# A change to a kernel

A Trainium2 kernel in raw Bass. Each change is traced through the code before it is run; then its result is given, and at the end why.

## The inputs

From the reference program:

~~~python
D_MODEL = 1024
BATCH = 1
SEQ = 256
DEPTH = 2
MEM_LEN = 256
XA_HEADS = 4
XA_HEAD_DIM = D_MODEL // XA_HEADS
D_FF = 256 * ((8 * D_MODEL // 3 + 255) // 256)
BRANCH_W = D_MODEL // 2
S5_GROUP = 16
S5_GROUPS = BRANCH_W // S5_GROUP
S5_STATE = 64
LRU_HEADS = 8
LRU_HEAD_DIM = BRANCH_W // LRU_HEADS
LRU_CONV = 4
LRU_C = 8.0
RW_HEAD_DIM = 64
RW_HEADS = BRANCH_W // RW_HEAD_DIM
RW_DECAY_RANK = 64
RW_A_RANK = 64
RW_GATE_RANK = 128
RW_COLS = 3 * BRANCH_W + RW_DECAY_RANK + RW_A_RANK + RW_GATE_RANK
N_BRANCH = 3
IN_COLS = BRANCH_W + 2 * BRANCH_W + RW_COLS + N_BRANCH * D_MODEL
IN_SPLITS = [BRANCH_W, 2 * BRANCH_W, 3 * BRANCH_W, 3 * BRANCH_W + RW_COLS]
RW_SPLITS = [BRANCH_W, 2 * BRANCH_W, 3 * BRANCH_W, 3 * BRANCH_W + RW_DECAY_RANK,
             3 * BRANCH_W + RW_DECAY_RANK + RW_A_RANK]
ALPHA = (2 * DEPTH) ** 0.25
BETA = (8 * DEPTH) ** -0.25
LN_EPS = 1e-5
RW_GN_EPS = 64e-5
kernel_name = "hybrid_s5_rglru_rwkv7_deepnorm_trunk"
~~~

The reference program's inputs, by name, type and shape:

~~~text
x: float32 [1, 256, 1024]
mem: float32 [1, 256, 1024]
ffn1_wg: float32 [2, 1024, 2816]
ffn1_wu: float32 [2, 1024, 2816]
ffn1_wd: float32 [2, 2816, 1024]
ln1_g: float32 [2, 1024]
ln1_b: float32 [2, 1024]
w_in: float32 [2, 1024, 6400]
s5_lam_re: float32 [2, 32, 64]
s5_lam_im: float32 [2, 32, 64]
s5_log_dt: float32 [2, 32]
s5_b_re: float32 [2, 32, 64, 16]
s5_b_im: float32 [2, 32, 64, 16]
s5_c_re: float32 [2, 32, 16, 64]
s5_c_im: float32 [2, 32, 16, 64]
s5_d: float32 [2, 512]
s5_glu_w1: float32 [2, 512, 1024]
s5_glu_w2: float32 [2, 512, 1024]
lru_conv_w: float32 [2, 4, 512]
lru_conv_b: float32 [2, 512]
lru_wa: float32 [2, 8, 64, 64]
lru_ba: float32 [2, 512]
lru_wx: float32 [2, 8, 64, 64]
lru_bx: float32 [2, 512]
lru_lambda: float32 [2, 512]
lru_w_out: float32 [2, 512, 1024]
rw_mu: float32 [2, 1792]
rw_w0: float32 [2, 512]
rw_w_up: float32 [2, 64, 512]
rw_a0: float32 [2, 512]
rw_a_up: float32 [2, 64, 512]
rw_g_up: float32 [2, 128, 512]
rw_k_k: float32 [2, 512]
rw_k_a: float32 [2, 512]
rw_r_k: float32 [2, 8, 64]
rw_ln_g: float32 [2, 512]
rw_ln_b: float32 [2, 512]
rw_w_out: float32 [2, 512, 1024]
mix_w_out: float32 [2, 1024, 1024]
ln2_g: float32 [2, 1024]
ln2_b: float32 [2, 1024]
xa_wq: float32 [2, 1024, 1024]
xa_wkv: float32 [2, 1024, 2048]
xa_wo: float32 [2, 1024, 1024]
ln3_g: float32 [2, 1024]
ln3_b: float32 [2, 1024]
ffn2_wg: float32 [2, 1024, 2816]
ffn2_wu: float32 [2, 1024, 2816]
ffn2_wd: float32 [2, 2816, 1024]
ln4_g: float32 [2, 1024]
ln4_b: float32 [2, 1024]
~~~

## The kernel

This version passes the check below. Parts that the changes do not touch are left out, as marked.

~~~python
from contextlib import ExitStack
import concourse.bass as bass
import numpy as np
from concourse import mybir
ALU = mybir.AluOpType
ACT = mybir.ActivationFunctionType
AX = mybir.AxisListType
F32 = mybir.dt.float32
F32R = mybir.dt.float32r
P = 128
D = 1024
T = 256
M = 256
L = 2
F = 2816
W = 512
NF = F // P
ND = D // P
NW = W // P
NT = T // P
# ... lines 21 to 29 left out
ALPHA = (2 * L) ** 0.25
# ... lines 31 to 33 left out
SPLIT = 3
PIECE = 1024
# ... lines 36 to 46 left out
ROWS_B = [(f"ln{n}_{x}", ND) for n in range(4) for x in "gb"]
CONST = [("ident", P), ("heads", P), ("maskG", P), ("strictT", C), ("off1T", C)] + \
# ... lines 49 to 51 left out
    at, where = start, {}
# ... lines 53 to 56 left out
CCOL, NCONST = columns(CONST)
PCOL_A, NA = columns(ROWS_A)
PCOL_B, NB = columns(ROWS_B, P)
def constants():
# ... lines 61 to 66 left out
    put("ident", p == j)
# ... lines 68 to 80 left out
    put("cols", np.array([np.pi / 2, 1e-12, GN_EPS, -0.5, LN_EPS / ALPHA ** 2, 1.0, 0.0, 0.0], np.float32)[None, :])
    return c
def ffn_items(i):
    out = []
    for j in range(NF // 2):
# ... lines 86 to 92 left out
    return out + [(f"d{i}", NF // 2 - 1)]
def plan():
# ... lines 95 to 98 left out
    mid += [("mix", j) for j in range(4)] + [("v", 2), ("v", 3)]
    zs = [zs[0], ("k0", 0)] + zs[1:6] + [("s5o", 0)] + zs[6:8] + [("s5o", 1)] + zs[8:10] + [("s5o", 2)] + zs[10:] + [("s5o", 3)]
    out = ffn_items(0) + [("bT", 0)] + zs + mid + [("q", j) for j in range(4)] + [("attn", h) for h in range(XH)]
    return out + [("wo", j) for j in range(4)] + ffn_items(1)
BANKS_OF = {"rowsT": 1, "memT": 4, "cT": 2, "bT": 4, "k0": 1, "s5o": 1, "g0": 2, "u0": 2, "g1": 2, "u1": 2, "z": 1, "gate": 1, "w1": 2, "w2": 2,
            "lru": 2, "rw": 2, "k": 1, "v": 1, "q": 1, "attn": 1}
NOT_WEIGHTS = ("attn", "rowsT", "cT", "bT", "k0", "s5o", "memT")
PLAN = plan()
WIDE = ("g0", "u0", "g1", "u1")
PIECES = [(kind, j, m) for kind, j in PLAN if kind not in NOT_WEIGHTS for m in range(2)]
# ... lines 109 to 120 stand in the diff
ROTA = [(x, b) for x in PLAN for b in range(BANKS_OF.get(x[0], 0))]
ROTA_AT = {x: n for n, x in enumerate(ROTA)}
ZORD = [x[1] for x in PLAN if x[0] == "z"]
def trunk(nc, io, consts, out):
    with ExitStack() as ctx:
# ... lines 126 to 136 left out
        def sem(name, n=None):
            s = nc.alloc_semaphore(name)
            per_layer[s.name] = n
            return s
        def at(s, n):
            return s, layer[0] * per_layer[s.name] + n
        raw, raw_at = sb("ring_raw", RAW * PIECE)
        ring_lo = nc.alloc_sbuf_tensor_at("ring_lo", [P, RAW * PIECE], F32R, offset=raw_at)
        ring_hi, _ = sb("ring_hi", SPLIT * PIECE, F32R)
        xtok_t, _ = sb("x_tok", NT * D)
        xT_t, _ = sb("xT", 2 * ND * T, F32R)
# ... lines 148 to 151 left out
        cst, _ = sb("constants", (NCONST + 7) // 8 * 8)
        pcol, _ = sb("param_columns", 2 * P)
        small, _ = sb("small", 512)
        wgate, _ = sb("lru_gate_weights", 2 * NW * P)
        ups, _ = sb("up_weights", 2 * W)
        bT, _ = sb("s5_b", 2 * NW * P)
        cT, _ = sb("s5_c", 2 * NW * P)
# ... lines 159 to 175 left out
        ident = const("ident")
# ... lines 177 to 180 left out
        xT = [view(xT_t, i * ND * T, ND, T) for i in range(2)]
# ... lines 182 to 241 left out
        xf = view(work, 6144, ND, T)
# ... lines 243 to 275 left out
        banks = [ctx.enter_context(nc.psum_tensor(f"bank{b}", [P, 512], F32)) for b in range(4)]
        upper = ctx.enter_context(nc.psum_tensor("banks4to7", [P, 2048], F32))
# ... lines 278 to 284 left out
        def rota(kind, j, b=0):
            return ROTA_AT[((kind, j), b)] % 4
# ... lines 287 to 297 left out
        s_piece = sem("piece_multiplied", len(PIECES))
        s_hi = sem("weights_hi")
# ... lines 300 to 306 stand in the diff
        s_oh = sem("o_hi", 4)
        s_par = sem("parameters_loaded", 16 * N_PAR_DMA)
# ... lines 309 to 313 left out
        s_sum = sem("ffn_halves_added", 4 * NF)
        s_silu = sem("silu_done", NF)
        s_h = sem("hidden_done", NF)
# ... lines 317 to 321 left out
        s_xha = sem("xT_hi_from_act", 8)
        s_xhd = sem("xT_hi_from_dve", 8)
        s_lnx = sem("ln_normalised_dve", 4)
        s_zuh = sem("zu_rounded", 1)
# ... lines 326 to 333 stand in the diff
        s_p2 = sem("prep_act", 6)
        s_p3 = sem("prep_pool", 6)
# ... lines 336 to 431 left out
        def released(item, b):
            kind, j = item
            if kind in WIDE:
                return s_sum, sum_count(kind, j, b)
            if kind == "rowsT":
                return s_pcol, 1
            if kind == "cT":
                return s_bce, b + 1
            if kind == "bT":
                return s_bce, 2 + b + 1
            if kind == "k0":
                return s_bce, 7
            if kind == "s5o":
                return s_y5d, j + 1
            if kind == "memT":
                return s_memTl, b + 1
            if kind == "z":
                return s_z, ZORD.index(j) + 1
            if kind == "gate":
                return s_gact, j + 1
            if kind == "w2":
                return s_glu, 2 * j + b + 1
            if kind == "w1":
                return s_m, 2 * j + b + 1
            if kind == "lru":
                return s_m, 4 + 2 * j + b + 1
            if kind == "rw":
                return s_m, 8 + 2 * j + b + 1
            if kind == "k":
                return s_kv, j + 1
            if kind == "v":
                return s_kv, 4 + j + 1
            if kind == "q":
                return s_q, j + 1
            if kind == "attn":
                return s_oe, j + 1
            raise KeyError(kind)
# ... lines 469 to 486 left out
        def number(kind, j, m, l=None):
# ... lines 488 to 496 left out
        def split_index(kind, j, m=1, ahead=0, l=None, further=True):
# ... lines 498 to 509 left out
            def mark(self, ins, s):
                ins.then_inc(s, 1)
                self.n[s.name] = self.n.get(s.name, 0) + 1
                return self.n[s.name]
            def then(self, ins, s=None):
                s = s or self.chain
                self.eng.wait_ge(s, self.mark(ins, s))
# ... lines 517 to 558 left out
        def _(sp):
# ... lines 560 to 562 left out
            def piece(l, n):
# ... lines 564 to 569 left out
            for l in range(L):
                if l == 0:
                    for n in range(RAW):
                        piece(0, n)
                    sp.wait_ge(s_zero, 1)
                    matrices = parameter_matrices(0)
                    for n in range(RAW, len(PIECES)):
                        piece(0, n)
# ... lines 578 to 581 left out
                else:
                    params = parameter_rows(l) + parameter_matrices(l)
                    for n in range(len(PIECES)):
                        piece(l, n)
                        for dst, src, s in params[4 * n:4 * n + 4]:
                            sp.dma_start(dst, src).then_inc(s, 16)
            for i, (t, c0, n) in enumerate(LAST_PARTS):
# ... lines 589 to 592 left out
        def _(pe):
            mm = nc.tensor.matmul
            def claim(kind, j, b=0):
                r = ROTA_AT[((kind, j), b)]
                if r >= 4:
                    pe.wait_ge(*at(*released(*ROTA[r - 4])))
                elif layer[0]:
                    s, v = released(*max((x for x in ROTA if ROTA_AT[x] % 4 == r), key=ROTA_AT.get))
                    pe.wait_ge(*at(s, v - per_layer[s.name]))
                return banks[r % 4]
            def take(kind, j, m):
# ... lines 604 to 606 left out
                _, nk, cols = source(0, kind, j, m)
                return [slot(ring_hi, SPLIT_AT[n] % SPLIT, nk, cols), slot(ring_lo, n % RAW, nk, cols)]
            def mm3(o, a, b, first, last, **kw):
                mm(o, a[0], b[0], start=first, stop=False, **kw)
                mm(o, a[0], b[1], start=False, stop=False, **kw)
                return mm(o, a[1], b[0], start=False, stop=last, **kw)
            def half_chunk(kind, j, m, src, ready=None):
                if (kind, j) in PLAIN:
                    n = number(kind, j, m)
                    loaded(pe, n)
                    w, o = slot(raw, n % RAW, NW, 256), claim(kind, j, m)
# ... lines 618 to 621 left out
                elif kind in SQUARE:
                    o, w = claim(kind, j, m), take(kind, j, m)
# ... lines 624 to 627 left out
                elif kind in WIDE:
                    n, o = number(kind, j, m), claim(kind, j, m)
# ... lines 630 to 638 left out
                else:
                    if m == 0:
                        claim(kind, j)
                    o = banks[rota(kind, j)]
                    w = take(kind, j, m)
                    for i, k in enumerate(range(ND) if kind == "k" else (4, 5, 0, 1, 6, 7, 2, 3)):
                        if ready is not None and i % 2 == 0:
# ... lines 646 to 649 left out
            def first_chunk(kind, j, n):
                order, wide = (4, 5, 6, 7, 0, 1, 2, 3), kind in WIDE
                ws, os = [], []
                for m in range(2):
                    if wide or m == 0:
                        o = claim(kind, j, m)
                    os.append((o[:, 0:T], o[:, T:2 * T]) if wide else (o[:, m * T:(m + 1) * T],) * 2)
                    ws.append(take(kind, j, m))
                    for i, k in enumerate(order):
                        if m == 0 and i % 2 == 0:
                            if k < 4:
                                pe.wait_ge(*at(s_xha, 2 * n + k // 2 + 1))
                            else:
                                pe.wait_ge(*at(s_xhd, 2 * n + k // 2 - 1))
                        for w in ws[m]:
                            mm(os[m][0], w[:, k, :], xT[0][:, k, :], start=((wide or m == 0) and i == 0 and w is ws[m][0]),
                               stop=(wide and i == ND - 1 and w is ws[m][1]), skip_group_check=True)
# ... lines 667 to 676 stand in the diff
            def program_start(kind, j):
                order = (4, 5, 6, 7, 0, 1, 2, 3)
                pieces = [number(kind, j, m) for m in range(2)]
                his = [slot(ring_hi, SPLIT_AT[n] % SPLIT, ND, P) for n in pieces]
                os = [claim(kind, j, m) for m in range(2)]
                for m in range(2):
                    pe.wait_ge(s_hi, SPLIT_AT[pieces[m]] + 1)
                    for i, k in enumerate(order):
                        if m == 0 and i % 2 == 0:
                            pe.wait_ge(s_preA if k < 4 else s_preD, k // 2 % 2 + 1)
                        mm(os[m][:, 0:T], his[m][:, k, :], xT[0][:, k, :], start=(i == 0), stop=False,
                           skip_group_check=True)
                for m in range(2):
                    for i, k in enumerate(order):
                        if m == 0 and i % 2 == 0:
                            pe.wait_ge(s_preX, i // 2 + 1)
                        mm(os[m][:, T:2 * T], his[m][:, k, :], xT[1][:, k, :], start=False, stop=(i == ND - 1),
                           skip_group_check=True)
                for m in range(2):
                    lo = take(kind, j, m)[1]
                    for i, k in enumerate(order):
                        last = mm(os[m][:, 0:T], lo[:, k, :], xT[0][:, k, :], start=False, stop=(i == ND - 1),
# ... lines 699 to 703 left out
            def token_piece(kind, j, m, src, first):
                w = take(kind, j, m)
                for t in range(NT):
                    for h in range(2):
                        last = mm3(banks[4 + 2 * t + h][:, :], [x[:, held(kind, j) + m, t * P:(t + 1) * P] for x in src],
                                   [x[:, 0, 512 * h:512 * (h + 1)] for x in w], first and m == 0, False)
                last.then_inc(s_piece, 1)
            def by_token(kind, j, src, first, last_chunk):
                if last_chunk:
                    return token_last(kind, j, src)
                for m in range(2):
                    token_piece(kind, j, m, src, first)
            def token_last(kind, j, src):
                ws = [take(kind, j, m) for m in range(2)]
                for t in range(NT):
                    for h in range(2):
                        for m, w in enumerate(ws):
# ... lines 721 to 726 left out
            def ffn(i):
                for kind, j in ffn_items(i):
                    if kind[0] in "gu":
                        if kind == "g0" and j == 0 and layer[0] == 0:
# ... lines 731 to 733 left out
                        else:
                            by_channel(kind, j, xT)
                    elif kind == "cT":
                        turn_bc("cT", (0, 1))
                    elif kind == "rowsT":
                        o = claim("rowsT", 0)
# ... lines 740 to 742 left out
                        nc.tensor.transpose(o[:, 0:NA], prow[0:NA, 0, :], ident[0:NA, 0:NA])
                        nc.tensor.transpose(o[:, P:P + NB - P], prow[0:NB - P, 1, :], ident[0:NB - P, 0:NB - P])\
                            .then_inc(s_rowsT, 1)
                    else:
                        if j == 0 and (i or layer[0]):
# ... lines 748 to 757 stand in the diff
                    last = turn(0, d)
# ... lines 759 to 770 stand in the diff
                    pe.wait_ge(*at(s_p3, b + 1 + (2 if kind == "bT" else 0)))
                    for t in range(NW):
                        last = nc.tensor.transpose(o[:, t * P:(t + 1) * P], src[:, t, :], ident)
                    last.then_inc(s_bcT, 1)
            def s5_k0():
                o = claim("k0", 0)
                for t in range(NW):
                    for i in range(2):
                        for q in range(4):
                            c = slice(32 * q, 32 * q + 32)
# ... lines 781 to 784 left out
            for t in range(NT):
                pe.wait_ge(s_prex[t], 16)
                for b in (2, 3, 0, 1):
                    for d in (2 * b, 2 * b + 1):
                        last = nc.tensor.transpose(banks[4 + b][:, (d % 2) * T + t * P:(d % 2) * T + (t + 1) * P],
                                                   xtok[:, t, d * P:(d + 1) * P], ident)
                    if t == 1:
                        last.then_inc(s_preT, 1)
            for i in range(15):
                mm(banks[1][:, 0:P], ident, ident, start=True, stop=True)
            for l in range(L):
# ... lines 796 to 798 left out
                ln_turn(0, lambda: turn_bc("bT", (2, 3)))
                zq = list(ZORD)
                def z_chunk():
                    if len(zq) == len(ZORD):
                        first_chunk("z", zq.pop(0), 0)
                    else:
                        by_channel("z", zq.pop(0), xT)
                def s5_in(t):
# ... lines 807 to 812 left out
                    for i in range(2):
                        for j, w in enumerate((bT1, bT)):
                            for q in range(4):
                                r = slice(32 * q, 32 * q + 32)
# ... lines 817 to 820 left out
                def s5_out(t):
# ... lines 822 to 825 left out
                    o = claim("s5o", t)[:, 0:T].rearrange("p (j k) -> p j k", j=2)
                    def term(j, at_k, n, w, c, i, stop=False):
                        for q in range(4):
                            r = slice(32 * q, 32 * q + 32)
# ... lines 830 to 832 left out
                    for q in range(4):
                        r = slice(32 * q, 32 * q + 32)
# ... lines 835 to 847 left out
                for step in (("in", 1), None, ("out", 0), ("in", 2), None, ("out", 1), ("in", 3), None, ("out", 2), None):
                    if step is None or step == ("in", 1):
                        z_chunk()
                        z_chunk()
                    if step is None:
# ... lines 853 to 1030 left out
                for c in range(NC):
# ... lines 1032 to 1071 left out
                    if c >= 1:
                        for h in range(8):
                            t, par = h // 2, h % 2
                            r = slice(C * par, C * par + C)
# ... lines 1076 to 1079 left out
                os = [claim("memT", 0, b) for b in range(4)]
                for b in range(4):
                    for d in (2 * b, 2 * b + 1):
                        for t in range(2):
                            last = nc.tensor.transpose(os[b][:, (d % 2) * M + t * P:(d % 2) * M + (t + 1) * P],
                                                       memtok[:, t, d * P:(d + 1) * P], ident)
# ... lines 1086 to 1090 left out
                def memory_values(j):
                    o = claim("v", j)
# ... lines 1093 to 1114 left out
                for j in range(4):
                    pe.wait_ge(*at(s_ml, j + 1))
                    by_token("mix", j, merged_r, j == 0, j == 3)
                memory_values(2)
                ln_turn(1)
                memory_values(3)
                def scores(h):
# ... lines 1122 to 1124 left out
                    o = claim("attn", h)
# ... lines 1126 to 1130 left out
                def turn_p(h):
                    pe.wait_ge(*at(s_pn, h + 1))
                    for t in range(NT):
                        for m in range(2):
                            last = nc.tensor.transpose(banks[rota("attn", h)][:, m * T + t * P:m * T + (t + 1) * P],
                                                       attn_p[:, h, t, m * P:(m + 1) * P], ident)
# ... lines 1137 to 1145 left out
                by_channel("q", 1, xT)
                scores(0)
                by_channel("q", 2, xT)
                scores(1)
                by_channel("q", 3, xT)
# ... lines 1151 to 1155 left out
                def project(j, m):
                    pe.wait_ge(*at(s_oe, j + 1))
                    token_piece("wo", j, m, oT, j == 0)
# ... lines 1159 to 1166 left out
                project(1, 1)
                project(2, 0)
# ... lines 1169 to 1178 stand in the diff
            def f(o, i, func, **kw):
                return nc.scalar.activation(o, i, func, **kw)
            hi_at = [0]
            def hi_to(kind, j, m=1, ahead=0, l=None, further=True):
                while hi_at[0] <= split_index(kind, j, m, ahead, l, further):
                    i = hi_at[0]
                    if i >= SPLIT:
                        act.wait_ge(s_piece, SPLITS[i - SPLIT] + 1)
                    loaded(act, SPLITS[i])
                    st.mark(f(hi_flat(i), raw_flat(SPLITS[i]), ACT.Copy), s_hi)
                    hi_at[0] += 1
            def normalise(n, t):
                if t == 1:
                    act.wait_ge(*at(s_lnc, n + 1))
                    act.wait_ge(*at(s_lnr, NT * n + 2))
                    x = xtok[:, 1, 0:512]
                    st.mark(f(x, x, ACT.Copy, scale=rstd[1]), s_lnxa)
# ... lines 1196 to 1211 stand in the diff
                act.wait_ge(*at(s_sum, sum_count(f"g{i}", j, 1)))
                st.mark(f(sil[j % 2], sil[j % 2], ACT.Silu), s_silu)
            def hidden_hi(i, j):
                hi_to(f"u{i}", j, 1, ahead=2)
                act.wait_ge(*at(s_h, i * (NF // 2) + j + 1))
# ... lines 1217 to 1220 left out
            def rotation(q, *piece):
                act.wait_ge(*at(s_rot, 4 * q + 1))
                sl = slice(8 * q, 8 * q + 8)
                st.mark(f(sinT[:, sl, :], rot[0], ACT.Sin, scale=float(np.pi)), s_rots)
                hi_to(*piece)
                act.wait_ge(*at(s_rot, 4 * q + 2))
                st.mark(f(cosT[:, sl, :], rot[1], ACT.Sin, scale=-float(np.pi), bias=HALF_PI), s_rots)
            for dst, src, s in parameter_rows(0):
                act.dma_start(dst, src).then_inc(s, 16)
            for b in range(2):
                act.wait_ge(s_preT, 3 + b)
                f(xT[0][:, 2 * b:2 * b + 2, :], bank(4 + b, 2, T), ACT.Copy).then_inc(s_preA, 1)
            for l in range(L):
# ... lines 1234 to 1258 left out
                steps = {2: [prep1], 4: [prep2, prep3], 5: [lambda: rotation(0, "u0", 5, 0)],
                         8: [lambda: rotation(1, "u0", 8, 0)], 9: [lambda: prep_evac("cT", (0, 1))]}
                for j in range(NF // 2):
                    if j in steps:
                        hi_to("g0", j)
                    for g in steps.get(j, ()):
# ... lines 1265 to 1267 left out
                def ln_weights(n):
# ... lines 1269 to 1278 left out
                    for k, x in enumerate("gb"):
                        act.dma_start(lnbc[:, k, :], io[f"ln{n + 1}_{x}"][l].unsqueeze(0).to_broadcast([P, D]))\
                            .then_inc(s_lnw, 16)
                ln_weights(0)
                hi_to("z", ZORD[0], 0, further=False)
                normalise(0, 0)
# ... lines 1285 to 1291 stand in the diff
                dst.update({6 + k: zrw[:, 2 * k:2 * k + 2, 1:] for k in range(7)})
                act.wait_ge(*at(s_bce, 6))
                act.wait_ge(*at(s_rot, 8))
                for j in ZORD:
# ... lines 1296 to 1299 left out
                    if j == ZORD[10]:
# ... lines 1301 to 1303 left out
                    if j == ZORD[0]:
# ... lines 1305 to 1345 left out
                def glu_sigmoid(j, between):
                    for b in range(2):
                        if b:
                            hi_to(*between, further=False)
# ... lines 1350 to 1449 left out
                hi_to("mix", 0)
# ... lines 1451 to 1459 left out
                ln(1)
# ... lines 1461 to 1489 left out
                hi_to("wo", 0, 0)
                q_evac(3)
                hi_to("wo", 0)
# ... lines 1493 to 1497 left out
                hi_to("wo", 1, 0)
                p_evac(2)
                o_hi(1)
                hi_to("wo", 1)
                p_evac(3)
                o_hi(2)
                hi_to("wo", 2, 0)
                o_hi(3)
                ln_weights(2)
                hi_to("g1", 0, 0, further=False)
# ... lines 1508 to 1514 stand in the diff
                ln_weights(3)
                hi_to("d1", NF // 2 - 1, further=False)
                if l + 1 < L:
                    hi_to("g0", 0, 0, l=l + 1, further=False)
# ... lines 1519 to 1525 stand in the diff
        def _(dve):
            st = Steps(dve, c_dve)
# ... lines 1528 to 1530 left out
            def lo_to(kind, j, m=1, ahead=0, l=None, further=True):
                while lo_at[0] <= split_index(kind, j, m, ahead, l, further):
                    i = lo_at[0]
                    if LO_AT[SPLITS[i]][0] == "dve":
                        dve.wait_ge(s_hi, i + 1)
                        n = SPLITS[i]
                        st.mark(tt(lo_flat(n), raw_flat(n), hi_flat(i), ALU.subtract), s_lo["dve"])
                    lo_at[0] += 1
            def ln(n, kind, j, scale, after, within=(), between=(), halfway=()):
                if n in (1, 2):
                    dve.wait_ge(*at(s_xg, 4 * n - 2))
                for t in range(NT):
                    for h in range(2):
                        if t == 0 or h == 0:
                            dve.wait_ge(*at(s_acc, 3 * n + 2 * t + h + 1))
                        else:
                            done_chunk(dve, kind, j)
                        x = xtok[:, t, 512 * h:512 * h + 512]
                        ins = stt(x, banks[4 + 2 * t + h][:, :], scale, x, ALU.mult, ALU.add)
                        if h == 1:
                            st.then(ins, s_lny)
                        else:
                            st.then(ins)
                        st.then(v.bn_stats(stats[t][:, 6 * h:6 * h + 6], x))
                    st.then(v.bn_aggr(mv[t], stats[t]))
                    st.mark(ts(vare[t], mv[t][:, 1:2], LNE, None, ALU.add), s_lnv)
                    if t == 0:
                        for piece in halfway:
                            lo_to(*piece, further=False)
                if n == 3 and layer[0] == L - 1:
                    return
                x = xtok[:, 1, 0:512]
                st.mark(ts(x, x, mv[1][:, 0:1], None, ALU.subtract), s_lnc)
                for piece in within:
                    lo_to(*piece, further=False)
                dve.wait_ge(*at(s_lnr, NT * n + NT))
                x = xtok[:, 1, 512:D]
                st.mark(ts(x, x, mv[1][:, 0:1], rstd[1], ALU.subtract, ALU.mult), s_lnx)
                def affine(o, b):
                    for d in (2 * b, 2 * b + 1):
                        ins = ts(o[:, d, :], bank(4 + b, 2, T)[:, d % 2, :], pc(f"ln{n}_g", d), pc(f"ln{n}_b", d),
                                 ALU.mult, ALU.add)
                    return ins
                for piece in between:
                    lo_to(*piece, further=False)
# ... lines 1576 to 1587 stand in the diff
                ins = v.tensor_reduce(o[:, m * T:(m + 1) * T], x.rearrange("p (a t) -> p t a", a=2), AX.X, ALU.add)
                if kind[0] == "g" or m == 0:
                    return st.mark(ins, s_sum)
                st.then(ins, s_sum)
            def gate_sums(i, j):
                if layer[0] or i * (NF // 2) + j >= 2:
                    dve.wait_ge(*at(s_h, i * (NF // 2) + j - 1))
                add_halves(f"g{i}", j, 0, sil[j % 2])
                add_halves(f"g{i}", j, 1, sil[j % 2])
            def up_sum(i, j, m):
                if m == 0 and (layer[0] or i * (NF // 2) + j >= 2):
                    dve.wait_ge(*at(s_hl, i * (NF // 2) + j - 1))
                add_halves(f"u{i}", j, m, htmp[j % 2])
            def product(i, j):
                dve.wait_ge(*at(s_silu, i * (NF // 2) + j + 1))
# ... lines 1603 to 1626 left out
            for b in (2, 3):
                dve.wait_ge(s_preT, b - 1)
                v.tensor_copy(xT[0][:, 2 * b:2 * b + 2, :], bank(4 + b, 2, T)).then_inc(s_preD, 1)
            for b in (2, 3, 0, 1):
# ... lines 1631 to 1634 left out
                sl = slice(2 * b, 2 * b + 2)
                tt(xT[1][:, sl, :], bank(4 + b, 2, T), xT[0][:, sl, :], ALU.subtract).then_inc(s_preX, 1)
# ... lines 1637 to 1643 left out
            def angle_reduced():
# ... lines 1645 to 1649 left out
                st.then(ts(rnd, rnd, MAGIC, None, ALU.subtract))
# ... lines 1651 to 1662 left out
            def softplus_series(first, end):
                for k in range(first, end, -2):
# ... lines 1665 to 1697 left out
            def factor_imaginary():
# ... lines 1699 to 1701 left out
                st.then(tt(t1, t1, t2, ALU.subtract))
                st.then(tt(fi, t1, den, ALU.mult))
            def factor_next():
                st.then(tt(t1, fr, lbr, ALU.mult))
                st.then(tt(t2, fi, nim, ALU.mult))
                st.then(tt(fr1, t1, t2, ALU.subtract))
# ... lines 1708 to 1710 left out
            def turns_product(q):
                sl = slice(8 * q, 8 * q + 8)
                time = const("time")[:, 0:H].unsqueeze(1).to_broadcast([P, 8, H])
                st.then(tt(rot[0], time, phi[:, sl].unsqueeze(2).to_broadcast([P, 8, H]), ALU.mult))
            def turns_fraction():
                st.then(tt(rot[0], rot[0], rot[1], ALU.subtract), s_rot)
            def turns_size():
                st.then(stt(rot[1], rot[0], -1.0, rot[0], ALU.mult, ALU.max), s_rot)
            def rotation_square(q):
                sl = slice(8 * q, 8 * q + 8)
                dve.wait_ge(*at(s_rots, 2 * q + 2))
                st.then(stt(rot[2], sinT[:, sl, :], -2.0, sinT[:, sl, :], ALU.mult, ALU.mult))
            def rotation_sine(q):
                sl = slice(8 * q, 8 * q + 8)
                st.then(stt(sinT[:, sl, :], sinT[:, sl, :], 2.0, cosT[:, sl, :], ALU.mult, ALU.mult), s_rot)
            def rotation_cosine(q):
                st.then(ts(cosT[:, 8 * q:8 * q + 8, :], rot[2], 1.0, None, ALU.add), s_rot)
            def ffn1_step(j):
                lo_to("g0", j, 0, further=False)
# ... lines 1730 to 1741 left out
                lo_to("g0", j, 1, further=False)
# ... lines 1743 to 1752 left out
                lo_to("u0", j, 0, further=False)
                if j in (4, 7):
                    st.then(ts(rot[1], rot[1], MAGIC, None, ALU.subtract))
# ... lines 1756 to 1761 left out
                lo_to("u0", j, 1, further=False)
# ... lines 1763 to 1771 left out
                lo_to("u0", j, 1, 1, further=False)
# ... lines 1773 to 1779 left out
                lo_to("u0", j, 1, 2, further=False)
# ... lines 1781 to 1788 left out
            for l in range(L):
                layer[0] = l
# ... lines 1791 to 1797 stand in the diff
                    src = upper[:, :].rearrange("p (h b c) -> p h b c", h=2, b=2)[:, :, b, 0:T]\
                        .rearrange("p h (i k) -> p h i k", i=2)
# ... lines 1800 to 1805 left out
                    st.then(tt(s5w[:, :, 1, :], s5m[:, 0, :, 1, :], s5m[:, 1, :, 0, :], ALU.subtract))
# ... lines 1807 to 1812 left out
                    lo_to(*piece)
# ... lines 1814 to 1823 left out
                lo_to("z", ZORD[1], further=False)
# ... lines 1825 to 1828 left out
                lo_to("z", ZORD[1])
                dve.wait_ge(*at(s_xg, 2))
                for t in range(NW):
                    for b in range(2):
                        lo_to("z", ZORD[2 + 2 * t + b], 0)
                        s5_half(t, b, ("z", ZORD[2 + 2 * t + b]))
                def shift(a, n):
                    before = shifted[:, 0:n, :]
                    st.then(tt(before, zrw[:, a:a + n, 0:T], zrw[:, a:a + n, 1:T + 1], ALU.subtract))
# ... lines 1838 to 1851 left out
                lo_to("z", ZORD[10], 0)
                shift(12, 2)
                s5_skip(2)
                lo_to("z", ZORD[10])
                shift(4, 2)
                lo_to("z", ZORD[11], 0)
                shift(6, 2)
                lo_to("z", ZORD[11])
# ... lines 1860 to 1862 left out
                lo_to("z", ZORD[12], 0)
                shift(0, 4)
                lo_to("z", ZORD[12])
# ... lines 1866 to 1876 left out
                st.then(tt(sw, dec, sw, ALU.subtract), s_dec)
# ... lines 1878 to 1920 left out
                def merge(k):
                    j, b = (k % 4) // 2, k % 2
                    sl = slice(2 * (k % 4), 2 * (k % 4) + 2)
# ... lines 1924 to 2002 left out
                for i in range(5):
# ... lines 2004 to 2024 left out
                    if i == 2:
                        dve.wait_ge(*at(s_ylh, 1))
                        st.mark(tt(ly_r[1], ly, ly_r[0], ALU.subtract), s_yll)
                    lo_to(*fill[i + 1], 0, further=False)
                for c in range(NC):
                    dve.wait_ge(*at(s_U, c + 1))
                    for par in range(2):
                        r = slice(C * par, C * par + C)
# ... lines 2033 to 2048 left out
                def mem_lo(b):
                    dve.wait_ge(*at(s_memTe, b + 1))
                    sl = slice(2 * b, 2 * b + 2)
                    st.mark(tt(memT[1][:, sl, :], bank(rota("memT", 0, b), 2, M), memT[0][:, sl, :], ALU.subtract),
# ... lines 2053 to 2074 left out
                def merged_lo(j):
                    dve.wait_ge(*at(s_mh, j + 1))
                    sl = slice(2 * j, 2 * j + 2)
                    st.mark(tt(merged_r[1][:, sl, :], merged[:, sl, :], merged_r[0][:, sl, :], ALU.subtract), s_ml)
                lo_to("v", 0, further=False)
                dve.wait_ge(*at(s_yrwh, 1))
                st.mark(tt(yrw_r[1], wk[0], yrw_r[0], ALU.subtract), s_yrwl)
# ... lines 2082 to 2090 left out
                lo_to("mix", 0, 0)
                merged_lo(2)
# ... lines 2093 to 2099 stand in the diff
                    k = slice(NT * h, NT * h + NT)
                    st.then(v.tensor_reduce(nmax[:, k], bank(rota("attn", h), NT, M), AX.X, ALU.max))
                    st.then(ts(nmax[:, k], nmax[:, k], -1.0 / 16.0, None, ALU.mult), s_mx)
                def normalise(h):
                    dve.wait_ge(*at(s_ex2, h + 1))
                    k = slice(NT * h, NT * h + NT)
# ... lines 2106 to 2110 left out
                def o_evac(h):
                    dve.wait_ge(*at(s_o, h + 1))
                    dve.wait_ge(*at(s_oh, h + 1))
                    sl = slice(2 * h, 2 * h + 2)
                    st.mark(tt(oT[1][:, sl, :], bank(rota("attn", h), 2, T), oT[0][:, sl, :], ALU.subtract), s_oe)
# ... lines 2116 to 2122 left out
                lo_to("wo", 0, 0)
                score_max(2)
                lo_to("wo", 0)
# ... lines 2126 to 2129 left out
                lo_to("wo", 1, 0)
                o_evac(1)
                lo_to("wo", 1)
                o_evac(2)
# ... lines 2134 to 2144 stand in the diff
            tt(xtok[:, 0, :], xtok[:, 0, :], lnbc[:, 1, :], ALU.add).then_inc(s_last, 1)
            st.then(stt(xtok[:, 1, :], xtok[:, 1, :], mv[1][:, 0:1], lnbc[:, 0, :], ALU.subtract, ALU.mult))
# ... lines 2147 to 2151 left out
        def _(pool):
# ... lines 2153 to 2155 left out
            g.memset(reg_r[:, 7296:8192], 0.0)
            g.memset(wgate[:, :], 0.0).then_inc(s_zero, 1)
# ... lines 2158 to 2164 stand in the diff
                    if t == 0:
# ... lines 2166 to 2184 stand in the diff
                st.then(tt(lo_flat(n), raw_flat(n), hi_flat(i), ALU.subtract), s_lo["pool"])
            def hidden_lo(i, j):
                pool.wait_ge(*at(s_hh, i * (NF // 2) + j + 1))
                at_j = held("d", j)
                hi, lo = (x[:, at_j:at_j + 2, :].rearrange("p a t -> p (a t)") for x in hT)
                st.mark(tt(lo, htmp[j % 2], hi, ALU.subtract), s_hl)
            piece_lo("g0", 0, 0, 0)
            for l in range(L):
# ... lines 2193 to 2211 left out
                for i in range(4):
# ... lines 2213 to 2215 left out
                    st.then(tt(bt_tmp[0], bt_tmp[0], bt_tmp[1], ALU.add if i % 2 else ALU.subtract))
# ... lines 2217 to 2229 left out
                st.then(g.tensor_scalar(o_neg, o_re, -1.0, None, ALU.mult), s_c1)
                tt(c_tmp[0], ci, lr, ALU.mult)
# ... lines 2232 to 2238 stand in the diff
                st.then(g.memset(lx[:, :, 0:3], 0.0), s_zz)
# ... lines 2240 to 2249 stand in the diff
        'lru_wa', 'lru_ba', 'lru_wx', 'lru_bx', 'lru_lambda', 'lru_w_out', 'rw_mu', 'rw_w0', 'rw_w_up', 'rw_a0',
        'rw_a_up', 'rw_g_up', 'rw_k_k', 'rw_k_a', 'rw_r_k', 'rw_ln_g', 'rw_ln_b', 'rw_w_out', 'mix_w_out', 'ln2_g',
# ... lines 2252 to 2268 left out
~~~

## The check

Each version is built for the chip and then run in the instruction-level simulator with its race detector on. The run must end, and the outputs must be finite and agree with the reference within bounds. A version can fail by a data race, a semaphore race, a deadlock, NaN or inf, wrong values, a read of memory that it has not written, or a refusal by the build. The simulator fills memory that was never written with NaN and refuses most reads of bytes that still belong to an earlier tile.

## Change 1, to the kernel above

~~~diff
--- before.py
+++ after.py
@@ -109,12 +109,12 @@
 INDEX = {x: n for n, x in enumerate(PIECES)}
 PLAIN = (("w1", 0),)
 SQUARE = ("w1", "w2", "lru", "rw")
-POOL_LO = [("g0", 0, 0), ("g1", 0, 0), ("z", 0, 0)]
+POOL_LO = [(_kind, 0, _m) for _kind in ("g0", "g1", "z") for _m in range(2)]
 SPLIT_AT = {}
 LO_AT = {}
 for _n, _x in enumerate(PIECES * L):
     if _x[:2] not in PLAIN:
-        _who = "pool" if _x in POOL_LO else "dve"
+        _who = "pool" if _x in POOL_LO and _n != 1 else "dve"
         SPLIT_AT[_n] = len(SPLIT_AT)
         LO_AT[_n] = (_who, sum(w == _who for w, _ in LO_AT.values()))
 SPLITS = list(SPLIT_AT)
@@ -300,7 +300,6 @@
         s_lo = {"dve": sem("weights_lo_dve"), "pool": sem("weights_lo_pool")}
         s_hh = sem("hidden_hi", NF)
         s_hl = sem("hidden_lo", NF)
-        s_xTp = sem("xT_lo_from_pool", 8)
         s_mh = sem("merged_hi", 4)
         s_ml = sem("merged_lo", 4)
         s_memTl = sem("memory_lo", 4)
@@ -326,8 +325,8 @@
         s_zul = sem("zu_low", 1)
         s_lnxa = sem("ln_normalised_act", 8)
         s_lnT = sem("ln_turned", 20)
-        s_xTa = sem("xT_from_act", 8)
-        s_xTd = sem("xT_from_dve", 8)
+        s_xTa = sem("xT_from_act", 12)
+        s_xTd = sem("xT_lo", 16)
         s_xg = sem("x_tok_scaled_by_pool", 6)
         s_xgd = sem("x_tok_scaled_by_dve", 10)
         s_p1 = sem("prep_dve", 4)
@@ -667,10 +666,7 @@
                 for m in range(2):
                     for i, k in enumerate(order):
                         if m == 0 and i % 2 == 0:
-                            if k < 4:
-                                pe.wait_ge(*at(s_xTp, 2 * n + k // 2 + 1))
-                            else:
-                                pe.wait_ge(*at(s_xTd, 2 * n + k // 2 - 1))
+                            pe.wait_ge(*at(s_xTd, 4 * n + i // 2 + 1))
                         last = mm(os[m][1], ws[m][0][:, k, :], xT[1][:, k, :], start=False,
                                   stop=(i == ND - 1), skip_group_check=True)
                     last.then_inc(s_piece, 1)
@@ -748,10 +744,19 @@
                             pe.wait_ge(*at(s_lny, 3 * NT * i))
                         pe.wait_ge(*at(s_hl, i * (NF // 2) + j + 1))
                         by_token(kind, j, hT, j == 0, j == NF // 2 - 1)
-            def ln_turn(n, between=None):
+            def keep_clocked(o, count):
+                for _ in range(count):
+                    nc.tensor.transpose(o[:, 0:P], ident, ident)
+            def last_bank():
+                item = max((x for x in ROTA if ROTA_AT[x] % 4 == 0), key=ROTA_AT.get)
+                pe.wait_ge(*at(*released(*item)))
+                return banks[0]
+            def ln_turn(n, between=None, idle=None):
                 def turn(t, d):
                     return nc.tensor.transpose(banks[4 + d // 2][:, (d % 2) * T + t * P:(d % 2) * T + (t + 1) * P],
                                                xtok[:, t, d * P:(d + 1) * P], ident)
+                if idle is not None:
+                    keep_clocked(idle, 11)
                 pe.wait_ge(*at(s_lny, NT * n + NT))
                 pe.wait_ge(*at(s_lnxa, NT * n + 1))
                 for d in range(ND):
@@ -759,12 +764,16 @@
                 last.then_inc(s_lnT, 1)
                 if between:
                     between()
+                if idle is not None:
+                    keep_clocked(idle, 8)
                 pe.wait_ge(*at(s_lnx, n + 1))
                 for b in (2, 3, 0, 1):
                     if b == 0:
                         pe.wait_ge(*at(s_lnxa, NT * n + 2))
                     turn(1, 2 * b)
                     turn(1, 2 * b + 1).then_inc(s_lnT, 1)
+                if idle is not None:
+                    keep_clocked(idle, 4)
             def turn_bc(kind, bs):
                 for b in bs:
                     o, src = claim(kind, 0, b), (c_bd if kind == "cT" else b_bd)[b]
@@ -1169,10 +1178,10 @@
                 project(2, 1)
                 pe.wait_ge(*at(s_oe, 4))
                 token_last("wo", 3, oT)
-                ln_turn(2)
+                ln_turn(2, idle=claim("g1", 0, 0))
                 ffn(1)
                 if l + 1 < L:
-                    ln_turn(3)
+                    ln_turn(3, idle=last_bank())
         @block.scalar
         def _(act):
             st = Steps(act, c_act)
@@ -1196,16 +1205,18 @@
                     return
                 act.wait_ge(*at(s_lnb, n + 1))
                 st.mark(f(xtok[:, 0, :], xtok[:, 0, :], ACT.Identity, scale=rstd[0], bias=nbias[0]), s_lnxa)
-            def ln(n):
+            def ln(n, third=None):
                 def affine(o, b):
                     for d in (2 * b, 2 * b + 1):
                         ins = f(o[:, d, :], bank(4 + b, 2, T)[:, d % 2, :], ACT.Identity, scale=pc(f"ln{n}_g", d),
                                 bias=pc(f"ln{n}_b", d))
                     return ins
+                if third:
+                    hi_to(*third, further=False)
                 for b in range(2):
                     act.wait_ge(*at(s_lnT, 5 * n + 4 + b))
                     st.mark(affine(xT[0], b), s_xha)
-                for b in range(2):
+                for b in (3, 0, 1):
                     st.mark(affine(xf, b), s_xTa)
             def silu(i, j):
                 hi_to(f"u{i}", j, 1, ahead=1, further=False)
@@ -1285,7 +1296,7 @@
                 prep_evac("bT", (0, 1))
                 hi_to("z", ZORD[0], further=False)
                 normalise(0, 1)
-                ln(0)
+                ln(0, ("z", ZORD[1], 0))
                 prep_evac("bT", (2, 3))
                 dst = {0: zu[:, 0:2, :], 1: zu[:, 2:4, :], 2: lx[:, 0:2, 3:], 3: lx[:, 2:4, 3:],
                        4: ly[:, 0:2, :], 5: ly[:, 2:4, :]}
@@ -1508,7 +1519,7 @@
                 normalise(2, 0)
                 hi_to("g1", 0, 1, further=False)
                 normalise(2, 1)
-                ln(2)
+                ln(2, ("u1", 0, 0))
                 for j in range(NF // 2):
                     silu(1, j)
                     hidden_hi(1, j)
@@ -1519,7 +1530,7 @@
                     normalise(3, 0)
                     hi_to("g0", 0, 1, l=l + 1, further=False)
                     normalise(3, 1)
-                    ln(3)
+                    ln(3, ("u0", 0, 0, 0, l + 1))
                 else:
                     normalise(3, 0)
         @block.vector
@@ -1576,12 +1587,18 @@
                 for b in range(2, 4):
                     dve.wait_ge(*at(s_lnT, 5 * n + b))
                     st.mark(affine(xT[0], b), s_xhd)
-                for piece in after:
-                    lo_to(*piece, further=False)
-                for b in range(2, 4):
+                if n == 1:
+                    lo_to(*after, further=False)
+                st.then(affine(xf, 2))
+                for i, b in enumerate((2, 3, 0, 1)):
                     sl = slice(2 * b, 2 * b + 2)
-                    st.then(affine(xf, b))
+                    if b != 2:
+                        dve.wait_ge(*at(s_xTa, 3 * n + i))
+                    if b < 2:
+                        dve.wait_ge(*at(s_xha, 2 * n + b + 1))
                     st.mark(tt(xT[1][:, sl, :], xf[:, sl, :], xT[0][:, sl, :], ALU.subtract), s_xTd)
+                if after and n != 1:
+                    lo_to(*after, further=False)
             def add_halves(kind, j, m, o):
                 dve.wait_ge(*at(s_piece, INDEX[(kind, j, m)] + 1))
                 x = banks[rota(kind, j, m)]
@@ -1791,7 +1808,7 @@
                 for j in range(NF // 2):
                     ffn1_step(j)
                 lo_to("d0", NF // 2 - 1, further=False)
-                ln(0, "d0", NF // 2 - 1, 0.5 / ALPHA, [("z", ZORD[0])])
+                ln(0, "d0", NF // 2 - 1, 0.5 / ALPHA, ("z", ZORD[1], 0))
                 def s5_half(t, b, piece):
                     sl = slice(4 * t + b, 4 * t + b + 3, 2)
                     cs, sn = (x[:, sl, :].unsqueeze(2).to_broadcast([P, 2, 2, H]) for x in (cosT, sinT))
@@ -2093,7 +2110,7 @@
                 lo_to("mix", 0)
                 merged_lo(3)
                 lo_to("v", 2, 0, further=False)
-                ln(1, "mix", 3, 1.0 / ALPHA, [("q", 0, 0)], [("v", 3, 0)], [("v", 3)], [("v", 2)])
+                ln(1, "mix", 3, 1.0 / ALPHA, ("q", 0, 0), [("v", 3, 0)], [("v", 3)], [("v", 2)])
                 lo_to("q", 0)
                 def score_max(h):
                     dve.wait_ge(*at(s_sc, h + 1))
@@ -2134,11 +2151,11 @@
                 lo_to("wo", 2, 0)
                 o_evac(3)
                 lo_to("wo", 3, further=False)
-                ln(2, "wo", 3, 1.0 / ALPHA, [("g1", 0)])
+                ln(2, "wo", 3, 1.0 / ALPHA, ("u1", 0, 0))
                 for j in range(NF // 2):
                     hidden(1, j)
                 lo_to("d1", NF // 2 - 1, further=False)
-                ln(3, "d1", NF // 2 - 1, 0.5 / ALPHA, [("g0", 0, 1, 0, l + 1)] if l + 1 < L else [])
+                ln(3, "d1", NF // 2 - 1, 0.5 / ALPHA, ("u0", 0, 0, 0, l + 1) if l + 1 < L else None)
             dve.wait_ge(*at(s_lnw, 32 * 4))
             dve.wait_ge(*at(s_lnxa, NT * 3 + 1))
             st.then(tt(xtok[:, 0, :], xtok[:, 0, :], lnbc[:, 0, :], ALU.mult))
@@ -2158,7 +2175,7 @@
             def ln(n, first=None):
                 final = n == 3 and layer[0] == L - 1
                 if first:
-                    piece_lo(*first)
+                    piece_lo(*first, 0)
                 for t in range(NT):
                     pool.wait_ge(*at(s_lnv, NT * n + t + 1))
                     st.then(tt(rstd[t], vare[t], NEG_HALF, ALU.pow), s_lnr)
@@ -2166,19 +2183,17 @@
                         st.mark(g.tensor_scalar(nbias[0], mv[0][:, 0:1], rstd[0], -1.0, ALU.mult, ALU.mult), s_lnb)
                 if final:
                     return
-                for b in range(2):
-                    pool.wait_ge(*at(s_xTa, 2 * n + b + 1))
-                    sl = slice(2 * b, 2 * b + 2)
-                    st.mark(tt(xT[1][:, sl, :], xf[:, sl, :], xT[0][:, sl, :], ALU.subtract), s_xTp)
+                if first:
+                    piece_lo(*first, 1)
                 if n >= 2:
                     return
                 pool.wait_ge(*at(s_lnw, 32 * (n + 1)))
-                pool.wait_ge(*at(s_xTd, 2 * n + 2))
+                pool.wait_ge(*at(s_xTd, 4 * n + 4))
                 pool.wait_ge(*at(s_lnT, 5 * n + 5))
                 for t in range(NT if n else 1):
                     st.then(tt(xtok[:, t, :], xtok[:, t, :], lnbc[:, 0, :], ALU.mult), s_xg)
                     st.then(tt(xtok[:, t, :], xtok[:, t, :], lnbc[:, 1, :], ALU.add), s_xg)
-            def piece_lo(kind, j, m, l=None):
+            def piece_lo(kind, j, l, m):
                 n = number(kind, j, m, l)
                 i = SPLIT_AT[n]
                 pool.wait_ge(s_hi, i + 1)
@@ -2232,7 +2247,7 @@
                 st.then(tt(c_tmp[1], cr, li, ALU.mult))
                 st.then(tt(o_im, c_tmp[0], c_tmp[1], ALU.subtract), s_c1)
                 hidden_lo(0, 10)
-                ln(0, ("z", ZORD[0], 0))
+                ln(0, ("z", ZORD[0], l))
                 pool.wait_ge(*at(s_bce, 6))
                 pool.wait_ge(*at(s_rot, 8))
                 st.then(g.memset(zrw[:, :, 0:1], 0.0), s_zz)
@@ -2240,10 +2255,10 @@
                 pool.wait_ge(*at(s_nrm, 1))
                 st.then(tt(kkn, kkn, NEG_HALF.to_broadcast([P, 2 * NT * NW]), ALU.pow), s_nrr)
                 ln(1)
-                ln(2, ("g1", 0, 0))
+                ln(2, ("g1", 0, l))
                 for j in range(NF // 2):
                     hidden_lo(1, j)
-                ln(3, ("g0", 0, 0, l + 1) if l + 1 < L else None)
+                ln(3, ("g0", 0, l + 1) if l + 1 < L else None)
 N_PAR_DMA = len(ROWS_A) + len(ROWS_B)
 _INS = ['x', 'mem', 'ffn1_wg', 'ffn1_wu', 'ffn1_wd', 'ln1_g', 'ln1_b', 'w_in', 's5_lam_re', 's5_lam_im', 's5_log_dt',
         's5_b_re', 's5_b_im', 's5_c_re', 's5_c_im', 's5_d', 's5_glu_w1', 's5_glu_w2', 'lru_conv_w', 'lru_conv_b',
~~~

### Trace

1. Hunks in order.
- `POOL_LO` gains the m=1 pieces of g0, g1 and z; piece `_n == 1` stays with DVE.
- `s_xTp` goes. `s_xTa` becomes 12 per layer, `s_xTd` 16.
- For the `xT[1]` products `first_chunk` waits on `s_xTd` only.
- `keep_clocked`, `last_bank` and `idle` add PE transposes into a low bank (0 to 3).
- ACT `ln` takes `third` and computes `xf` for b = 3, 0, 1. Its call sites for n = 0, 2, 3 pass a third piece.
- DVE `ln` computes `xf` b=2, then all four `xT[1]` parts. `after` becomes one piece.
- Pool `ln` drops the `xT[1]` work, adds `piece_lo(..., 1)`, and waits `s_xTd` 4n+4. The `piece_lo` arguments are reordered.

2. Could the Pool low parts fall out of their count? Pool execution order is g0m0 (layer 0), z m0, z m1, g1 m0, g1 m1, g0 m0 and m1 (layer 1), then z and g1 again. `LO_AT` counts `PIECES * L` in that order. If `PIECES[1]` is (g0,0,1), as the PLAN beginning with `ffn_items(0)` suggests, the exception matches the single call `piece_lo("g0", 0, 0, 0)` before the loop. The new signature `(kind, j, l, m)` fits `("z", ZORD[0], l)` plus 0 or 1, and `("g0", 0, l + 1)`. DVE's `lo_to` steps over pool pieces without a mark. The counts agree.

3. Could the added high copy block ACT? For n=0, z1m0 is split i, z0m1 is i-1, z0m0 is i-2, and i-3 is the last piece of d0. `hi_to` waits for that piece's multiplication, which `token_last` issues before `ln_turn(0)`. For n=2 the piece three back is wo 3 m1. For n=3 it is d1's last piece. None depends on the LN that follows. The tuple `("u0", 0, 0, 0, l + 1)` maps to j=0, m=0, ahead=0, l+1. No cycle.

4. Could Pool's second `piece_lo` stall? It comes after both `rstd` values. ACT copies z0m1 between `normalise(0, 0)` and `normalise(0, 1)`. `normalise(0, 0)` needs `s_lnb`, which Pool marks at t=0, earlier. For n=3, ACT likewise copies g0m0 before and g0m1 between. DVE's `lo_to(*after, further=False)` waits for `s_hi` of the third piece, marked by ACT before its affines. For n=1, `lo_to` of q stays before the `xf` work. These waits resolve.

5. Counts of `s_xTd`. DVE order is (2, 3, 0, 1), one mark each, four LNs, 16 a layer. PE waits `4 * n + i // 2 + 1` with k = 4,5 / 6,7 / 0,1 / 2,3, the same order. n=0 gives 1..4, n=2 gives 9..12. If layer 1's g0 is called with n=-1 (the call is left out), the value is 16-4+1 = 13, the first mark of n=3. `s_xTa`: ACT marks b=3, 0, 1 and DVE waits 3n+1, 3n+2, 3n+3 at i=1, 2, 3. At n=3 this ends at 12. Every wait meets its own block.

6. Does each subtraction have its operands? b=2: `st.then(affine(xf, 2))` waits for completion after both `xT[0]` writes of b=2 and 3. b=3: `s_xTa` 3n+1 covers `xf`, and the same `then` follows the DVE `xT[0]` b=3 write. b=0, 1: both `s_xTa` and `s_xha` 2n+b+1 are waited. Operands are SBUF on DVE, legal. Only the last of an affine pair signals; the Trainium skill gives ScalarE and VectorE queues as strict FIFO.

7. ACT now writes `xf` part 3, formerly DVE's. Could an older access of those work bytes remain open? ACT waits `s_lnT` 5n+5; PE reached it after `s_lnx`, which DVE marks after its earlier work and after `s_lnr` from Pool. Older users on the three engines lie behind that chain. Later overwriters behind the first product also lie behind `s_xTd` 4n+4, hence behind ACT's and DVE's `xf` use. Other aliases are in left-out lines.

8. Bank 7: DVE's `affine(xT[0], 3)` reads `bank(4 + 3, 2, T)` after `s_lnT` 5n+3. ACT's `affine(xf, 3)` reads the same bank after 5n+5 and four ACT instructions. Is there an edge from `s_xhd` to ACT? None is printed. "PSUM — Partial Sum Buffer" in the Trainium skill says reads against reads on one bank and quadrant collide if simultaneous. The read data itself has no hazard, as both only read.

9. How close in time are they? By the cycle table, a 256-wide DVE read from PSUM costs about 390 ns, so four affines take about 1.6 µs from `s_lnT` 5n+2. ACT starts after the b=3, 0, 1 turns, six more transposes, and spends about 1.4 µs on `xT[0]` parts 0 and 1 before touching bank 7. For n=1 DVE first runs one 1024-element subtraction, near 1.1 µs, while PE performs the eight turns; ACT's bank 7 read still falls later by a narrow margin. The collision is possible without an edge, but is not the expected schedule.

10. PE's next writes to banks 4 to 7 follow `first_chunk`, which waits `s_xTd` 4n+4. DVE reached that after `s_xTa` 3n+3, so ACT's reads of banks 7, 4 and 5 are over. Removing `s_xTp` lost no edge here.

11. Idle transposes. `claim("g1", 0, 0)` waits for the item four places earlier in `ROTA`. wo has no bank, so that is attn 0, released by `s_oe` 1, already met. Garbage lands in columns 0:128; `first_chunk` later clears the bank with `start=True` and overwrites. `last_bank` waits for the latest item of bank 0, a late g1 or u1 half released by `s_sum`; it is evaluated after `ffn(1)`, so DVE can reach it. Layer 1's first claim rewrites that bank. `ident` is fp32 in SBUF and the output fp32 PSUM, as in the existing turns.

12. `after` is None only when n=3 in the last layer, where DVE returns early. Pool's scaling of `xtok` still follows `s_lnT` 5n+5 and now all four subtractions.

13. Forecast: counts, operands and ring order hold. The riskiest new access is ACT's read of bank 7 in `affine(xf, 3)`. Its data is ordered by `act.wait_ge(*at(s_lnT, 5 * n + 4 + b))` and its reuse by `pe.wait_ge(*at(s_xTd, 4 * n + i // 2 + 1))`. Only the unordered read-read pair with DVE stays open, and its timing favours separation. A pass is more likely, with a bank conflict as the chief alternative.

Verdict before the run: it passes the check (chance of passing: 69 in 100).

### Result

The version failed with a data race.

~~~text
PsumBankConflict: PSUM bank conflict (core 0): Activation READ(banks4to7) and the earlier DVE READ(banks4to7) both use PSUM bank 7, partitions 0-31, and nothing orders them: the earlier instruction is DVE instruction #218 and engine Activation is only synchronized with DVE instructions through #214.
Prior Instruction I-16382 : DVE TensorScalarPtr out=[dt.float32r@xT_53_set+1792:[[4096, 128], [1, 256]]] in=[dt.float32@banks4to7_set+1792:[[2048, 128], [1, 256]], dt.float32@param_columns_59_set+135:[[256, 128], [1, 1]], dt.float32@param_columns_59_set+143:[[256, 128], [1, 1]]] op0=AluOpType.mult reverse0=False op1=AluOpType.add reverse1=False apply_transpose=False is_tensor_scalar_addr=False is_scalar_tensor_tensor=False is_tensor_tensor_scan=False negate_second_output=False  update:S[xT_hi_from_dve]++1
Current Instruction I-13864 : ACT Activation out=[dt.float32@work_57_set+7680:[[10240, 128], [1, 256]]] in=[dt.float32@banks4to7_set+1536:[[2048, 128], [1, 256]], dt.float32@param_columns_59_set+142:[[256, 128], [1, 1]], dt.float32@param_columns_59_set+134:[[256, 128], [1, 1]], 0] func=ActivationFunctionType.Identity 
~~~

## Trying a fix

Step 8 found this. DVE #218 is the second `affine(xT[0], 3)` read, raising `s_xhd` (`xT_hi_from_dve`). ACT's first `affine(xf, 3)` read also uses bank 7, but is synchronized only through DVE #214. ACT needs the mark at 2n+2; waiting immediately before its `xf` loop supplies it.

~~~diff
--- before.py
+++ after.py
@@ -1217,4 +1217,5 @@
                     act.wait_ge(*at(s_lnT, 5 * n + 4 + b))
                     st.mark(affine(xT[0], b), s_xha)
+                act.wait_ge(*at(s_xhd, 2 * n + 2))
                 for b in (3, 0, 1):
                     st.mark(affine(xf, b), s_xTa)
~~~

DVE marks `s_xhd` twice per LN, at b=2 and b=3, so 2n+2 covers both bank 7 reads, and eight per layer fits the semaphore's count. DVE reaches that mark before any `s_xTa` wait, so no cycle shows. The n=1 call first needs the high parts of v 3, whose ACT copies are likely before `ln(1)`. A later fault in the idle transposes or work aliases could still appear; a pass is favoured. Chance of passing: 85 in 100.

The patched version passed the check.

The run confirms that waiting for `s_xhd` at 2n+2 orders the bank 7 reads; the patched version was not run on a chip. It cures the fault and keeps the whole change. What it gives up is the overlap of ACT's `xf` work with DVE's `xT[0]` parts 2 and 3. The forecast's word on ACT's copies of v 3 before `ln(1)` guessed at left-out lines.

## Why change 1 failed

The deciding rule is in the PSUM page of the Trainium skill: two engines on one bank and quadrant need an order between them, reads against reads included, even at different bytes. Before the change ACT's `affine` loops touched only banks 4 and 5 and DVE's `affine` loops only 6 and 7. On a chip an actual overlap gives `PSUM_COLLISION` and mostly wrong read data. Whether this schedule overlaps there is not run.

The trace in hindsight. Step 8 found the exact pair and wrote "Is there an edge from `s_xhd` to ACT? None is printed." Step 9 then set that aside with a time estimate: "possible without an edge, but is not the expected schedule". The error lies in that move. The check asks for an ordering, and no estimate of microseconds supplies one. Step 13 repeated it: "its timing favours separation". Step 9 also places ACT's start too late: "six more transposes" is false for it, since ACT's first `affine(xT[0], 0)` waits for `s_lnT` 5n+4, which is four transposes after 5n+2.

Step 8's "The read data itself has no hazard, as both only read" is also false. The PSUM page says colliding readers mostly get wrong data.

Step 10's reuse argument concerns later PE writes and does not bear on this pair.

To carry over. When a change moves a PSUM access to another engine, list every access by the other engines to the same bank and 32-partition quadrant, and require an order between each such pair, by a semaphore wait or a chain of waits, reads against reads included; a timing estimate does not stand in for that order.
